# A change to a kernel

A Trainium2 kernel in raw Bass for eight cores. Each change is traced through the code before it is run; then its result is given, and at the end why.

## The inputs

From the reference program:

~~~python
D_MODEL = 1024
BATCH = 1
SEQ = 16384
DEPTH = 1
DEC_BATCH = 2
DEC_SEQ = 8192
PAST_LEN = 128
N_GROUPS = 3
WINDOWS = (128, 512, 2048)
DILATIONS = (1, 4, 16)
HEADS_PER_GROUP = 8
HEAD_DIM = 64
ATTN_WIDTH = HEADS_PER_GROUP * HEAD_DIM
QKV_WIDTH = N_GROUPS * ATTN_WIDTH
CONV_WIDTH = 512
CONV_K = 3
N_BRANCH = 2
IN_WIDTH = 3 * QKV_WIDTH + ATTN_WIDTH + 4 * CONV_WIDTH + N_BRANCH * D_MODEL
RMS_EPS = 1e-6
NEG_BIG = -1e30
kernel_name = "hybrid_dilated_attn_shortconv_encoder"
def setup_inputs(seed: int = 0) -> dict:
    key = jax.random.key(seed)
    ks = jax.random.split(key, 10)
    f32 = jnp.float32
    x_prompt = jax.random.normal(ks[0], (BATCH, SEQ, D_MODEL), f32)
    x_sample = jax.random.normal(ks[1], (DEC_BATCH, DEC_SEQ, D_MODEL), f32)
    norm_g = 1.0 + 0.02 * jax.random.normal(ks[2], (DEPTH, D_MODEL), f32)
    w_in = jax.random.normal(ks[3], (DEPTH, D_MODEL, IN_WIDTH), f32) * D_MODEL ** -0.5
    b_gate = 0.01 * jax.random.normal(ks[4], (DEPTH, N_BRANCH * D_MODEL), f32)
    conv_w = jax.random.normal(ks[5], (DEPTH, CONV_K, CONV_WIDTH), f32) * CONV_K ** -0.5
    w_attn_out = jax.random.normal(ks[6], (DEPTH, ATTN_WIDTH, D_MODEL), f32) * ATTN_WIDTH ** -0.5
    w_conv_out = jax.random.normal(ks[7], (DEPTH, CONV_WIDTH, D_MODEL), f32) * CONV_WIDTH ** -0.5
    w_o = jax.random.normal(ks[8], (DEPTH, D_MODEL, D_MODEL), f32) * D_MODEL ** -0.5
    final_g = 1.0 + 0.02 * jax.random.normal(ks[9], (D_MODEL,), f32)
    return {"x_prompt": x_prompt, "x_sample": x_sample, "norm_g": norm_g, "w_in": w_in,
            "b_gate": b_gate, "conv_w": conv_w, "w_attn_out": w_attn_out,
            "w_conv_out": w_conv_out, "w_o": w_o, "final_g": final_g}
~~~

## The kernel

This version passes the check below. Parts that the changes do not touch are left out, as marked.

~~~python
import numpy as np
import ml_dtypes
import concourse.bass as bass
import concourse.mybir as mybir
from concourse.bass_utils import run_bass_kernel_spmd
F32 = mybir.dt.float32
BF16 = mybir.dt.bfloat16
AF = mybir.ActivationFunctionType
ALU = mybir.AluOpType
NCORES = 8
D = 1024
INW = 9216
TOK_CORE = 4096
NHALF = 2
NOWN = 2048
XROWS = 6144
OWN0 = 1024
EPS = 1e-6
DIL = (1, 4, 16)
C_Q, C_K, C_V, C_ZA, C_HC, C_GB, C_GC, C_ZB, C_G = 0, 1536, 3072, 4608, 5120, 5632, 6144, 6656, 7168
X_BYTES = 84224
NT = XROWS // 128
NWS = 8
EMBED_WAIT = ("pe", "act", "dve", "pool")
VB_T = 192
def _slopes():
    n = 24
    s = 2.0 ** (-8.0 * np.arange(1, n + 1) / n)
    return s.astype(np.float32).reshape(3, 8)
def _etab():
    sl = _slopes()
    out = np.zeros((24, 128, 256), np.float32)
    off = np.arange(128).astype(np.int64)
    for t, base in enumerate((-64, 64)):
        ad = np.abs((off[:, None] + base) - off[None, :])
        valid = ad <= 64
        for g in range(3):
            for h in range(8):
                e = np.exp((-sl[g, h] * DIL[g]) * ad.astype(np.float32)).astype(np.float32)
                out[g * 8 + h, :, t * 128:(t + 1) * 128] = np.where(valid, e, 0.0)
    return out.astype(ml_dtypes.bfloat16)
def _patterns():
    idx = np.arange(128)
    p = np.zeros((128, 2, 64), np.float32)
    p[:, 0, :] = (idx < 64)[:, None]
    p[:, 1, :] = (idx >= 64)[:, None]
    return p.astype(ml_dtypes.bfloat16).reshape(128, 128)
class Res:
    __slots__ = ("ready", "free", "name")
    def __init__(self, name=""):
        self.ready = {}
        self.free = {}
        self.name = name
def _merge(dst, src):
    for k, v in src.items():
        if dst.get(k, 0) < v:
            dst[k] = v
class Eng:
    def __init__(self, name, semname, is_pe=False):
        self.name = name
        self.semname = semname
        self.count = 0
        self.waited = {}
        self.prog = []
        self.is_pe = is_pe
class View:
    def __init__(self, ap2d):
        self.t = ap2d.tensor
        self.off = ap2d.offset
        self.ps = ap2d.ap[0][0]
        self.w = ap2d.ap[1][1]
        self.base = ap2d
    def ap(self, col, dims, p0=0, npart=128):
        return bass.AP(self.t, self.off + p0 * self.ps + col, [[self.ps, npart]] + [list(d) for d in dims])
    def cols(self, c0, n, p0=0, npart=128):
        return self.ap(c0, [[1, n]], p0, npart)
class Builder:
    def __init__(self):
        self.nc = bass.Bass("TRN2", target_bir_lowering=False)
        self.engs = {
            "pe": Eng("pe", "s_pe", True),
            "act": Eng("act", "s_act"),
            "dve": Eng("dve", "s_dve"),
            "pool": Eng("pool", "s_pool"),
            "sp": Eng("sp", "s_sp"),
        }
        self.dma_counts = {}
        self.epoch = {}
        self.semnames = ["s_pe", "s_act", "s_dve", "s_pool"]
    def _waits(self, E, reads, writes, noepoch):
        waits = {} if (noepoch or E.is_pe) else dict(self.epoch)
        for r in reads:
            _merge(waits, r.ready)
# ... lines 94 to 104 left out
    def op(self, eng, fn, reads=(), writes=(), signal=True, noepoch=False):
        E = self.engs[eng]
        wl = self._waits(E, reads, writes, noepoch)
        tok = None
        if signal:
            E.count += 1
            tok = (E.semname, E.count)
        E.prog.append((wl, fn, tok, 1))
        if tok:
            for r in reads:
                if r.free.get(tok[0], 0) < tok[1]:
                    r.free[tok[0]] = tok[1]
            for w in writes:
                if w.ready.get(tok[0], 0) < tok[1]:
                    w.ready[tok[0]] = tok[1]
        return tok
    def pe_group(self, fns, reads=(), writes=()):
        E = self.engs["pe"]
        wl = self._waits(E, reads, writes, False)
        E.count += 1
        tok = (E.semname, E.count)
        n = len(fns)
        for i, fn in enumerate(fns):
            E.prog.append((wl if i == 0 else [], fn, tok if i == n - 1 else None, 1))
        for r in reads:
            if r.free.get(tok[0], 0) < tok[1]:
                r.free[tok[0]] = tok[1]
        for w in writes:
            if w.ready.get(tok[0], 0) < tok[1]:
                w.ready[tok[0]] = tok[1]
        return tok
    def dma(self, queue, semname, out, in_, reads=(), writes=(), noepoch=False):
        E = self.engs[queue]
        wl = self._waits(E, reads, writes, noepoch)
        if semname not in self.dma_counts:
            self.dma_counts[semname] = 0
            self.semnames.append(semname)
        self.dma_counts[semname] += 16
        tok = (semname, self.dma_counts[semname])
        E.prog.append((wl, lambda e: e.dma_start(out=out, in_=in_), tok, 16))
        for r in reads:
            if r.free.get(tok[0], 0) < tok[1]:
                r.free[tok[0]] = tok[1]
        for w in writes:
            if w.ready.get(tok[0], 0) < tok[1]:
                w.ready[tok[0]] = tok[1]
        return tok
    def barrier(self):
        ep = {}
        for k in ("pe", "act", "dve", "pool"):
            E = self.engs[k]
            if E.count:
                ep[E.semname] = E.count
        for s, v in self.dma_counts.items():
            ep[s] = v
        self.epoch = ep
class Buf:
    def __init__(self, view, res):
        self.v = view
        self.r = res
def build_program():
    B = Builder()
    nc = B.nc
    op, pe_group, dma = B.op, B.pe_group, B.dma
    xw = nc.dram_tensor("xw", [XROWS, D], F32, kind="ExternalInput")
    w_in = nc.dram_tensor("w_in", [INW, D], F32, kind="ExternalInput")
    w_ao = nc.dram_tensor("w_ao", [512, D], F32, kind="ExternalInput")
    w_co = nc.dram_tensor("w_co", [512, D], F32, kind="ExternalInput")
    w_o = nc.dram_tensor("w_o", [D, D], F32, kind="ExternalInput")
    gvec = nc.dram_tensor("gvec", [128, D], F32, kind="ExternalInput")
    fgvec = nc.dram_tensor("fgvec", [128, D], F32, kind="ExternalInput")
    cfp_d = nc.dram_tensor("cfp", [128, 32], F32, kind="ExternalInput")
    cbf_d = nc.dram_tensor("cbf", [128, 256], BF16, kind="ExternalInput")
    et_d = nc.dram_tensor("etab", [24 * 128, 256], BF16, kind="ExternalInput")
    y_d = nc.dram_tensor("y", [TOK_CORE, D], F32, kind="ExternalOutput")
    ga_d = nc.dram_tensor("ga_s", [4 * 128, TOK_CORE], BF16)
    gc_d = nc.dram_tensor("gc_s", [4 * 128, TOK_CORE], BF16)
    KOV = (1, 4, 16)
    GORD = (1, 2, 0)
    k_d = [nc.dram_tensor("k_s%d" % g, [128, KOV[g] * 128], BF16) for g in range(3)]
    v_d = [nc.dram_tensor("v_s%d" % g, [128, KOV[g] * VB_T], BF16) for g in range(3)]
    import contextlib
    es = contextlib.ExitStack()
    with es:
        def sb(name, shape, dt):
            return es.enter_context(nc.sbuf_tensor(name, shape, dt))
        WT = XROWS
        hnT_t = sb("hnT", [128, 8 * WT], BF16)
        wbf_t = sb("wbf", [128, NWS * 1024], BF16)
        et_t = sb("et", [128, 2 * 1536], BF16)
        X_t = sb("X", [128, X_BYTES // 2], BF16)
        cf_t = sb("cf", [128, 64], F32)
        stat_t = sb("stat", [128, 32], F32)
        cbf_t = sb("cbfs", [128, 256], BF16)
        patt_t = sb("patt", [128, 128], BF16)
        ps_t = es.enter_context(nc.psum_tensor("ps", [128, 4096], F32))
        sem = {}
        dma_sem_names = (["d_w%d" % i for i in range(NWS)] + ["d_cw%d" % i for i in range(8)]
                         + ["d_e0", "d_e1", "d_c", "d_c2", "d_gb", "d_fg", "d_wao", "d_wco", "d_g31"]
                         + ["d_xa%d" % i for i in range(6)] + ["d_x3%d" % i for i in range(6)] + ["d_y%d" % i for i in range(6)]
                         + ["d_ks%d" % i for i in range(3)] + ["d_vs%d" % i for i in range(3)]
                         + ["d_kl%d" % i for i in range(2)] + ["d_vl%d" % i for i in range(2)]
                         + ["d_ga%d" % i for i in range(2)] + ["d_gc%d" % i for i in range(2)]
                         + ["d_la%d" % i for i in range(2)] + ["d_lc%d" % i for i in range(2)]
                         + ["d_wo%d" % i for i in range(8)])
        for sname in ["s_pe", "s_act", "s_dve", "s_pool"] + dma_sem_names:
            sem[sname] = es.enter_context(nc.semaphore(sname))
        hnT = View(hnT_t[:])
        wbf = View(wbf_t[:])
        etv = View(et_t[:])
        cf = View(cf_t[:])
        stat = View(stat_t[:])
        patc = View(cbf_t[:, 0:128])
        patt = View(patt_t[:])
        ident = View(cbf_t[:, 128:256])
        XG = [Res("x%d" % i) for i in range((X_BYTES + 127) // 128)]
        def xg(boff, nbytes):
            return XG[boff // 128:(boff + nbytes + 127) // 128]
        def xr(boff, nbytes, dt):
            a = X_t[:, boff // 2:(boff + nbytes) // 2]
            if dt == F32:
                a = a.bitcast(F32)
            return View(a)
        def xb(boff, nbytes, dt):
            return Buf(xr(boff, nbytes, dt), xg(boff, nbytes))
        def bank(b, nb=1):
            return View(ps_t[:, 512 * b:512 * (b + nb)])
        def bank_bf(b):
            return View(ps_t[:, 512 * b:512 * (b + 1)].bitcast(BF16))
        R_bank = [Res("bank%d" % i) for i in range(8)]
        R_h = [Res("h%d" % i) for i in range(NT)]
        R_wbf = [Res() for _ in range(NWS)]
        R_et = [Res(), Res()]
        R_const = Res("const")
        R_cbf = Res()
        R_mh = Res()
        R_stat = [Res() for _ in range(8)]
        R_patt = Res()
        R_gad = [[Res() for _ in range(8)] for _ in range(4)]
        R_gcd = [Res() for _ in range(8)]
        R_kd = [Res() for _ in range(3)]
        R_vd = [Res() for _ in range(3)]
        def hres(a, b):
            return R_h[a // 128:(b - 1) // 128 + 1]
        xa = [xb(4096 * i, 4096, F32) for i in range(6)]
        CWX = 24576
        U_ = [xb(40960 + 2176 * i, 2064, F32) for i in range(4)]
        GZ_ = [xb(49664 + 2176 * i, 2056, F32) for i in range(4)]
        hcs_ = [xb(58368 + 2048 * i, 2048, F32) for i in range(2)]
        sz_ = [xb(62464 + 2048 * i, 2048, F32) for i in range(2)]
        ca_ = xb(66560, 2064, F32)
        gcs_ = [xb(68736 + 1152 * i, 1040, BF16) for i in range(2)]
        gb_ = xb(71040, 4096, F32)
        xn_ = [xb(75136 + 2048 * i, 2048, BF16) for i in range(4)] + [Buf(View(et_t[:, 1536:2560]), [R_et[1]])]
        QT0, KT0, VB0 = 0, 4096, 12288
        qt_ = [xb(24576 * i + QT0, 4096, BF16) for i in range(2)]
        kt_ = [xb(24576 * i + KT0, 8192, BF16) for i in range(2)]
        vb_ = [xb(24576 * i + VB0, 12288, BF16) for i in range(2)]
        vb32_ = [xr(24576 * i + VB0, 12288, F32) for i in range(2)]
        ACC0 = 49152
        acc_ = xb(ACC0, 16384, F32)
        pr_ = [xb(65536 + 2048 * i, 2048, BF16) for i in range(3)]
        rsc_ = [xb(71680 + 2048 * i, 2048, F32) for i in range(2)]
        th_ = [xb(75776 + 2048 * i, 2048, F32) for i in range(2)]
        gst_ = [xb(79872 + 1024 * i, 1024, BF16) for i in range(2)]
        wao_ = xb(0, 8192, BF16)
        wco_ = xb(8192, 8192, BF16)
        GA_ = [xb(16384, 4096, BF16), xb(24576, 4096, BF16)]
        GC_ = [xb(20480, 4096, BF16), xb(28672, 4096, BF16)]
        gx_ = [xb(o_, 2048, BF16) for o_ in (45056, 47104, 34816, 32768, 36864, 38912, 40960, 43008)]
        g31_ = xb(81920, 2048, BF16)
        R_jk = Res()
        junk_ = Buf(View(et_t[:, 2048:3072]), [R_jk])
        wo_ = [xb(49152 + 2048 * i, 2048, BF16) for i in range(8)]
        x3_ = [xb(65536 + 4096 * i, 4096, F32) for i in range(4)]
        def hf32(kt):
            a = hnT_t[:, kt * WT + 5120:kt * WT + 6144]
            return View(a.bitcast(F32))
        tga_ = [Buf(hf32(i), [Res()]) for i in range(4)]
        tgc_ = [Buf(hf32(4 + i), [Res()]) for i in range(4)]
        fgV = View(et_t[:, 0:2048].bitcast(F32))
        R_mrg = [[Res() for _ in range(8)] for _ in range(2)]
        def mrg(m, dt_):
            return hnT.cols(dt_ * WT + m * 512, 512)
        CF_HB, CF_CW, CF_FL, CF_BG, CF_MH = 0, 16, 28, 32, 48
        def load_consts():
            op("dve", lambda e: e.memset(cf.cols(CF_MH, 1), -0.5), writes=[R_mh])
            dma("sp", "d_c", View(cbf_t[:]).base, cbf_d.ap(), writes=[R_cbf])
            dma("sp", "d_c2", cf.cols(CF_CW, 32), cfp_d.ap(), writes=[R_const])
            op("dve", lambda e: e.tensor_scalar(out=cf.cols(CF_HB, 16), in0=cf.cols(CF_BG, 16), scalar1=0.5,
                                                scalar2=None, op0=ALU.mult), reads=[R_const], writes=[R_const])
            for k in range(2):
                op("dve", lambda e, k=k: e.tensor_scalar(out=patt.cols(64 * k, 64), in0=patc.cols(64 * k, 64),
                                                         scalar1=cf.cols(CF_FL + 3 * k, 1), scalar2=1.0,
                                                         op0=ALU.mult, op1=ALU.add), reads=[R_const, R_cbf], writes=[R_patt])
        def wload(sname, dst, col, res, after=()):
            dma("pool", sname, dst, bass.AP(w_in, col * D, [[D, 128], [1, D]]), reads=after, writes=res)
        wblocks = []
        for hp in range(4):
            for h in range(NHALF):
                for g in GORD:
                    for c in (C_Q, C_K, C_V):
                        wblocks.append(c + g * 512 + hp * 128)
                wblocks.append(C_ZA + hp * 128)
        for dt_ in range(4):
            wblocks.append(C_G + dt_ * 128)
            if dt_ < 3:
                wblocks.append(C_G + 1024 + dt_ * 128)
        wst = {"issued": 0, "i": 0}
        def wnext(expect_col):
            i = wst["i"]
            assert wblocks[i] == expect_col, (i, wblocks[i], expect_col)
            assert i < wst["issued"] <= i + NWS
            wst["i"] += 1
            return i % NWS
        def wahead(n):
            upto = min(wst["i"] + n, len(wblocks))
            while wst["issued"] < upto:
                i = wst["issued"]
                s = i % NWS
                wload("d_w%d" % s, wbf.cols(s * 1024, 1024), wblocks[i], [R_wbf[s]])
                wst["issued"] += 1
        def w_slot(s):
            return (lambda kt: wbf.cols(s * 1024 + kt * 128, 128)), [R_wbf[s]]
        def w_buf(b):
            return (lambda kt: b.v.cols(kt * 128, 128)), b.r
        def act_copy(out, in_, reads, writes):
            return op("act", lambda e: e.activation(out=out, in_=in_, func=AF.Copy), reads=reads, writes=writes)
        def dve_copy(out, in_, reads, writes):
            return op("dve", lambda e: e.tensor_copy(out=out, in_=in_), reads=reads, writes=writes)
        def proj_fm(bk, w, t0, n, c0=0):
            wf, wr = w
            bv = bank(bk)
            fns = []
            for kt in range(8):
                fns.append(lambda e, kt=kt: e.matmul(bv.cols(c0, n), lhsT=wf(kt), rhs=hnT.cols(kt * WT + t0, n),
                                                     start=(kt == 0), stop=(kt == 7)))
            return pe_group(fns, reads=wr + hres(t0, t0 + n), writes=[R_bank[bk]])
        stat_ctr = {"i": 0}
        def rms_stat(src, src_res, junk=junk_, eng="pool"):
# ... lines 345 to 357 left out
        def p1_stages(i, ti):
# ... lines 359 to 362 left out
            def L():
                dma("sp", xsem, xt.v.base, bass.AP(xw, ti * 128 * D, [[D, 128], [1, D]]),
                    writes=xt.r)
            def S():
                st["rstd"], st["rs"] = rms_stat(xt.v.base, xt.r, xn)
            def N():
                rstd, rs = st["rstd"], st["rs"]
                op("dve", lambda e: e.scalar_tensor_tensor(out=xn.v.base, in0=xt.v.base, scalar=rstd,
                                                           in1=gb_.v.base, op0=ALU.mult, op1=ALU.mult),
                   reads=xt.r + [rs] + R_gb, writes=xn.r)
            def T():
                pb = bank_bf(bk)
                fns = []
                for kt in range(8):
                    fns.append(lambda e, kt=kt: e.transpose(out=pb.cols(kt * 128, 128),
                                                            in_=xn.v.cols(kt * 128, 128), identity=ident.base))
                pe_group(fns, reads=xn.r + [R_cbf], writes=[R_bank[bk]])
            def E():
                cp = dve_copy if (i < 5 and i % 2) else act_copy
                cp(hnT.ap(ti * 128, [[WT, 8], [1, 128]]), bank_bf(bk).ap(0, [[128, 8], [1, 128]]),
                   [R_bank[bk]], [R_h[ti]])
            return [(0, 0, L), (3, 1, S), (3.7, 2, N), (5.3, 3, T), (5.4, 4, E)]
        order = [8, 9, 10, 11, 7] + list(range(12, 41)) + list(range(0, 7)) + list(range(41, 48))
# ... lines 386 to 396 left out
        def p1_until(t):
            while p1pos["i"] < len(p1ev) and p1ev[p1pos["i"]][0] <= t:
                p1ev[p1pos["i"]][3]()
                p1pos["i"] += 1
# ... lines 401 to 406 left out
        def conv_wload(ct, after=(), js=(0, 1, 2, 3)):
            for j in js:
                c = (C_HC, C_GC, C_ZB, C_GB)[j]
                sname, b = cwb[4 * ct + j]
                wload(sname, b.v.base, c + ct * 128, b.r, after)
        aring = {"i": 0}
        def abank():
            aring["i"] += 1
            return aring["i"] % 6
        cstep = {"i": 0}
        stores = []
        def conv_step(ct, c, mid=None, mid2=None):
            k = cstep["i"] % 2
            cstep["i"] += 1
# ... lines 421 to 423 left out
            def edge(tok, ucol):
                be = abank()
                proj_fm(be, w_hc, tok, 1, 0)
                proj_fm(be, w_gc, tok, 1, 1)
                act_copy(hcs.v.cols(0, 1), bank(be).cols(0, 1), [R_bank[be]], hcs.r)
                op("dve", lambda e: e.tensor_tensor(out=U.v.cols(ucol, 1), in0=bank(be).cols(1, 1),
                                                    in1=hcs.v.cols(0, 1), op=ALU.mult),
                   reads=[R_bank[be]] + hcs.r, writes=U.r)
# ... lines 432 to 449 left out
            if c == 7:
                edge(OWN0 + TOK_CORE, 514)
            a0 = 1 if c == 0 else 0
            n = 513 - a0 if c == 7 else 512 - a0
            cw0, cw1, cw2 = (cf.cols(CF_CW + ct * 3 + k_, 1) for k_ in range(3))
            cav = ca.v.cols(0, n)
            op("dve", lambda e: e.tensor_scalar(out=cav, in0=U.v.cols(a0 + 1, n), scalar1=cw1, scalar2=None, op0=ALU.mult),
               reads=U.r + [R_const], writes=ca.r)
            op("dve", lambda e: e.scalar_tensor_tensor(out=cav, in0=U.v.cols(a0, n), scalar=cw0, in1=cav,
# ... lines 459 to 463 left out
            if c < 7:
                dve_copy(U.v.cols(0, 2), U.v.cols(512, 2), U.r, U.r)
                dve_copy(GZ.v.cols(0, 1), GZ.v.cols(512, 1), GZ.r, GZ.r)
            o0 = 512 * c - 1 + a0
            stores.append(lambda: dma("sp", "d_gc%d" % k, bass.AP(gc_d, ct * 128 * TOK_CORE + o0, [[TOK_CORE, 128], [1, n]]),
                                      gcs.v.cols(0, n), reads=gcs.r, writes=R_gcd[max(c - 1, 0):c + 1]))
        LS, SS, NS, TS, ES = range(5)
        def pipe(events):
            for (st_, i) in events:
                first[i][st_]()
        pipe([(LS, 0)])
        conv_wload(0, (), (0,))
        load_consts()
        dma("sp", "d_gb", gb_.v.base, bass.AP(gvec, 0, [[D, 128], [1, D]]), writes=R_gb)
        pipe([(LS, i) for i in range(1, 6)])
        pipe([(SS, 0), (SS, 1), (NS, 0), (TS, 0)])
# ... lines 480 to 501 left out
                        continue
                    conv_step(ct, c)
                    stepi += 1
                    p1_until(21.5 + (stepi - 8) * 1.3)
                    stores.pop(0)()
                if sc == 3 and ct == 0:
                    wahead(3)
                if sc == 3 and ct == 1:
                    wahead(4)
        stores.pop(0)()
        p1_until(1e9)
        KTN = (17, 20, 32)
        pbank = {"i": 0}
        pb_ring = {"r": (0, 1, 4, 5)}
        def next_pbank():
            pbank["i"] += 1
            r = pb_ring["r"]
            return r[pbank["i"] % len(r)]
        units = [(hp, h, g) for hp in range(4) for h in range(NHALF) for g in GORD]
        def k_start(g, h):
            return OWN0 + NOWN * h - 64 * DIL[g]
        def proj_pieces(u, sq, sk, sv):
            hp, h, g = units[u]
            par = u % 2
            d = DIL[g]
            qt, kt, vb = qt_[par], kt_[par], vb_[par]
            nt, nov = KTN[g], KOV[g]
            nload = nov if h else 0
            pieces = []
            def vsub(t0, n):
                return xg(24576 * par + VB0 + t0 * 2 * VB_T, n * 2 * VB_T)
            def ksub(t0, n):
                return xg(24576 * par + KT0 + t0 * 256, n * 256)
            def start_piece():
                if nload:
                    dma("sp", "d_kl%d" % par, kt.v.cols(0, nload * 128), k_d[g].ap(), reads=[R_kd[g]], writes=ksub(0, nload))
                    dma("sp", "d_vl%d" % par, vb.v.cols(0, nload * VB_T), v_d[g].ap(), reads=[R_vd[g]], writes=vsub(0, nload))
                op("dve", lambda e: e.memset(vb32_[par].ap(32 + nload * VB_T // 2, [[VB_T // 2, nt - nload], [1, 32]]),
                                             1.0019378662109375), writes=vsub(nload, nt - nload))
                e0 = nt - nov if h else 0
                op("dve", lambda e: e.tensor_copy(out=vb.v.ap(64 + VB_T * e0, [[VB_T, nov], [1, 64]]),
                                                  in_=patt.ap(64 * h, [[0, nov], [1, 64]])),
                   reads=[R_patt], writes=vsub(e0, nov))
            pieces.append((0, start_piece))
            def permuted(dst, c, per):
                if g == 0:
                    return dst.v.ap(512 * c, [[1, 512]]), [[1, 512]]
                if g == 1:
                    return (dst.v.ap(128 * c, [[512, 4], [1, 128]]) if per else dst.v.ap(512 * c, [[128, 4], [1, 128]]),
                            [[1, 4], [4, 128]])
                return dst.v.ap(2048 * (c // 4) + 32 * (c % 4), [[128, 16], [1, 32]]), [[1, 16], [16, 32]]
            for c in range(4):
                def qpiece(c=c):
                    bk = next_pbank()
                    proj_fm(bk, w_slot(sq), OWN0 + NOWN * h + 512 * c, 512)
                    o, idims = permuted(qt, c, True)
                    act_copy(o, bank(bk).ap(0, idims), [R_bank[bk]], qt.r)
                pieces.append((512, qpiece))
            ks = k_start(g, h)
            def kpiece(c, n=512):
                def run():
                    bk = next_pbank()
                    off = c if g == 0 else 512 * c
                    proj_fm(bk, w_slot(sk), ks + off, n)
                    if g == 0:
                        o, idims = kt.v.ap(off, [[1, n]]), [[1, n]]
                    else:
                        o, idims = permuted(kt, c, False)
                    act_copy(o, bank(bk).ap(0, idims), [R_bank[bk]], kt.r)
                return run
            def vpiece(t0, n):
                def run():
                    bk = next_pbank()
                    bv = bank(bk)
                    fns = []
                    lo, hi = 10 ** 9, 0
                    wf, wr = w_slot(sv)
                    for tt in range(n):
                        t = t0 + tt
                        if g == 0:
                            p0 = ks + 128 * t
                        elif g == 1:
                            p0 = ks + 512 * (t // 4) + t % 4
                        else:
                            p0 = ks + 2048 * (t // 16) + t % 16
                        lo, hi = min(lo, p0), max(hi, p0 + 127 * d + 1)
                        for kk in range(8):
                            fns.append(lambda e, tt=tt, kk=kk, p0=p0: e.matmul(
                                bv.cols(tt * 128, 128), lhsT=hnT.ap(kk * WT + p0, [[d, 128]]),
                                rhs=wf(kk), start=(kk == 0), stop=(kk == 7)))
                    pe_group(fns, reads=wr + hres(lo, hi), writes=[R_bank[bk]])
                    dve_copy(vb.v.ap(t0 * VB_T, [[VB_T, n], [128, 2], [1, 64]]),
                             bv.ap(0, [[128, n], [64, 2], [1, 64]]), [R_bank[bk]], vsub(t0, n))
                return run
            if g == 0:
                if h:
                    kl = [(512, kpiece(128 + 512 * c)) for c in range(4)]
                else:
                    kl = [(512, kpiece(512 * c)) for c in range(4)] + [(128, kpiece(2048, 128))]
            else:
                kl = [(512, kpiece(c)) for c in range(nload // 4, nt // 4)]
            vl = [(128 * min(4, nt - t0), vpiece(t0, min(4, nt - t0))) for t0 in range(nload, nt, 4)]
            pieces += kl + vl
            def save_piece():
                t0 = nt - nov
                dma("sp", "d_ks%d" % g, k_d[g].ap(), kt.v.cols(t0 * 128, nov * 128), reads=ksub(t0, nov), writes=[R_kd[g]])
                dma("sp", "d_vs%d" % g, v_d[g].ap(), vb.v.cols(t0 * VB_T, nov * VB_T), reads=vsub(t0, nov), writes=[R_vd[g]])
            if h == 0:
                pieces.append((0, save_piece))
            return pieces
        obank = {"i": 0}
        prc = {"i": 0}
        def acc_res(quad):
            return xg(ACC0 + 2048 * quad, 2048) + xg(ACC0 + 8192 + 2048 * quad, 2048)
        def att_stages(u):
            hp, h, g = units[u]
            par, es_ = u % 2, hp % 2
            qt, kt, vb = qt_[par], kt_[par], vb_[par]
            items = []
            def tiles(quad, bi):
                if g == 0:
                    return 4 * quad + bi, 4 * quad + bi + 1
                if g == 1:
                    return 4 * bi + quad, 4 * (bi + 1) + quad
                return 4 * quad + bi, 16 + 4 * quad + bi
            qj = [(q_, j_) for j_ in range(2) for q_ in range(4)] if g == 1 else [(q_, j_) for q_ in range(4) for j_ in range(2)]
            for quad, j in qj:
                if True:
                    st = {}
                    def stage_a(quad=quad, j=j, st=st):
# ... lines 632 to 635 left out
                        sb_ = 2
                        fns = []
                        ta, tb = tiles(quad, 2 * j), tiles(quad, 2 * j + 1)
                        q0 = (quad * 4 + 2 * j) * 128
                        if g == 2:
                            mms = [(ta[0], 0, 0, 128), (ta[1], 128, 0, 128), (tb[0], 256, 128, 128), (tb[1], 384, 128, 128)]
                        else:
                            assert ta[1] == tb[0]
                            mms = [(ta[0], 0, 0, 128), (ta[1], 128, 0, 256), (tb[1], 384, 128, 128)]
                        for (tk, o, qo, n) in mms:
                            for hh in range(2):
                                bv = bank(sb_ + hh)
                                fns.append(lambda e, tk=tk, o=o, qo=qo, n=n, bv=bv, hh=hh: e.matmul(
                                    bv.cols(o, n), lhsT=kt.v.cols(tk * 128, 128, 64 * hh, 64),
                                    rhs=qt.v.cols(q0 + qo, n, 64 * hh, 64), start=True, stop=True))
                        pe_group(fns, reads=kt.r + qt.r, writes=[R_bank[sb_], R_bank[sb_ + 1]])
                        for hh in range(2):
                            bv = bank(sb_ + hh)
                            pres = xg(65536 + 2048 * pslot + 1024 * hh, 1024)
                            op("act", lambda e, bv=bv, hh=hh: e.activation(
                                out=prv.cols(hh * 512, 512), in_=bv.cols(0, 512), func=AF.Exp, scale=0.125),
                               reads=[R_bank[sb_ + hh]], writes=pres)
                            eoff = es_ * 1536 + (g * 2 + hh) * 256
                            op("dve", lambda e, hh=hh, eoff=eoff: e.tensor_tensor(
# ... lines 660 to 663 left out
                    def stage_b(quad=quad, j=j, st=st):
# ... lines 665 to 667 left out
                        obank["i"] += 1
                        bv = bank(ob)
                        fns = []
                        vres = []
                        for b2 in range(2):
                            for tk in tiles(quad, 2 * j + b2):
                                vres += xg(24576 * par + VB0 + tk * 2 * VB_T, 2 * VB_T)
                        ta, tb = tiles(quad, 2 * j), tiles(quad, 2 * j + 1)
                        if g == 2:
                            mms = [(ta[0], 0, 0, 128, True, False), (ta[1], 128, 0, 128, False, True),
                                   (tb[0], 256, 128, 128, True, False), (tb[1], 384, 128, 128, False, True)]
                        else:
                            mms = [(ta[1], 128, 0, 256, True, False), (ta[0], 0, 0, 128, False, False),
                                   (tb[1], 384, 128, 128, False, True)]
                        for hh in range(2):
                            for (tk, po, oo, n, st_, sp_) in mms:
                                fns.append(lambda e, tk=tk, po=po, oo=oo, n=n, st_=st_, sp_=sp_, hh=hh: e.matmul(
                                    bv.cols(hh * 256 + oo, n), lhsT=vb.v.cols(tk * VB_T + 64 * hh, 128),
                                    rhs=prv.cols(hh * 512 + po, n), start=st_, stop=sp_))
                        pe_group(fns, reads=pr_[pslot].r + vres, writes=[R_bank[ob]])
                        av_ = acc_.v
                        if g == 1:
                            act_copy(av_.ap(quad + 1024 * j, [[NOWN, 2], [4, 256]]), bv.ap(0, [[256, 2], [1, 256]]),
                                     [R_bank[ob]], acc_res(2 * j) + acc_res(2 * j + 1))
                            return
                        if g == 2:
                            av, ares = av_.ap(4 * quad + 2 * j, [[NOWN, 2], [1, 2], [16, 128]]), acc_.r
                            ov = bv.ap(0, [[256, 2], [128, 2], [1, 128]])
                        else:
                            av, ares = av_.ap(512 * quad + 256 * j, [[NOWN, 2], [1, 256]]), acc_res(quad)
                            ov = bv.ap(0, [[256, 2], [1, 256]])
                        op("dve", lambda e: e.tensor_tensor(out=av, in0=ov, in1=av, op=ALU.add),
                           reads=[R_bank[ob]] + ares, writes=ares)
                    items.append((stage_a, stage_b))
            return items
        fin_ctr = {"i": 0}
        def finalize_parts(hp, h, sza, cc):
            k = fin_ctr["i"] % 2
            fin_ctr["i"] += 1
# ... lines 707 to 711 left out
            def part0():
                act_copy(rsc.v.cols(0, 512, 0, 64), accV.cols(ca, 512, 64, 64), ares, rsc.r)
                act_copy(rsc.v.cols(0, 512, 64, 64), accV.cols(cb, 512, 0, 64), ares, rsc.r)
            def recip(q):
                op("dve", lambda e: e.reciprocal(out=rsc.v.cols(256 * q, 256), in_=rsc.v.cols(256 * q, 256)),
                   reads=rsc.r, writes=rsc.r)
            def part1():
                recip(0)
                bk = next_pbank()
                proj_fm(bk, w_slot(sza), OWN0 + NOWN * h + 512 * cc, 512)
                bv = bank(bk)
                op("act", lambda e: e.activation(out=th.v.base, in_=bv.cols(0, 512), func=AF.Tanh, scale=0.5),
                   reads=[R_bank[bk]], writes=th.r)
                op("dve", lambda e: e.scalar_tensor_tensor(out=th.v.base, in0=th.v.base, scalar=1.0,
                                                           in1=bv.cols(0, 512), op0=ALU.add, op1=ALU.mult),
                   reads=[R_bank[bk]] + th.r, writes=th.r)
            def part2():
                recip(1)
            def part3():
                op("dve", lambda e: e.tensor_tensor(out=rsc.v.cols(0, 512, 0, 64), in0=accV.cols(ca, 512, 0, 64),
                                                    in1=rsc.v.cols(0, 512, 0, 64), op=ALU.mult),
                   reads=ares + rsc.r, writes=rsc.r)
                op("dve", lambda e: e.tensor_tensor(out=rsc.v.cols(0, 512, 64, 64), in0=accV.cols(cb, 512, 64, 64),
                                                    in1=rsc.v.cols(0, 512, 64, 64), op=ALU.mult),
                   reads=ares + rsc.r, writes=rsc.r)
                op("dve", lambda e: e.scalar_tensor_tensor(
                    out=gst.v.base, in0=rsc.v.base, scalar=0.5, in1=th.v.base,
                    op0=ALU.mult, op1=ALU.mult),
                   reads=rsc.r + th.r, writes=gst.r)
                dma("sp", "d_ga%d" % k, bass.AP(ga_d, hp * 128 * TOK_CORE + NOWN * h + 512 * cc, [[TOK_CORE, 128], [1, 512]]),
                    gst.v.base, reads=gst.r, writes=[R_gad[hp][4 * h + cc]])
            return [(1, part0), (2, part1), (3, part2), (4, part3)]
        def load_etab(hp):
            es_ = hp % 2
            for g in range(3):
                src = bass.AP(et_d, (g * 8 + 2 * hp) * 128 * 256, [[256, 128], [128 * 256, 2], [1, 256]])
                dma("sp", "d_e%d" % es_, etv.ap(es_ * 1536 + g * 512, [[256, 2], [1, 256]]), src, writes=[R_et[es_]])
        slots = {}
        def take_slots(u):
            hp, h, g = units[u]
            slots[u] = tuple(wnext(c + g * 512 + hp * 128) for c in (C_Q, C_K, C_V))
            if g == 0:
                slots[("za", hp, h)] = wnext(C_ZA + hp * 128)
        def c_weights_1():
            dma("pool", "d_wao", wao_.v.ap(0, [[D, 4], [1, D]]), bass.AP(w_ao, 0, [[D, 128], [128 * D, 4], [1, D]]),
                writes=wao_.r)
            dma("pool", "d_wco", wco_.v.ap(0, [[D, 4], [1, D]]), bass.AP(w_co, 0, [[D, 128], [128 * D, 4], [1, D]]),
                writes=wco_.r)
        def c_weights_2(which):
            for i in which:
                dt_, j = 4 + i // 2, i % 2
                wload("d_cw%d" % i, gx_[i].v.base, C_G + 1024 * j + dt_ * 128, gx_[i].r)
        def c_weights_3(which):
            for dt_ in which:
                dma("pool", "d_wo%d" % dt_, wo_[dt_].v.base, bass.AP(w_o, dt_ * 128 * D, [[D, 128], [1, D]]), writes=wo_[dt_].r)
        def load_chunk(c):
            m = c % 2
            dma("sp", "d_la%d" % m, GA_[m].v.ap(0, [[512, 4], [1, 512]]),
                bass.AP(ga_d, 512 * c, [[TOK_CORE, 128], [128 * TOK_CORE, 4], [1, 512]]),
                reads=[R_gad[hp][c] for hp in range(4)], writes=GA_[m].r)
            dma("sp", "d_lc%d" % m, GC_[m].v.ap(0, [[512, 4], [1, 512]]),
                bass.AP(gc_d, 512 * c, [[TOK_CORE, 128], [128 * TOK_CORE, 4], [1, 512]]),
                reads=[R_gcd[c]], writes=GC_[m].r)
        gw0 = {}
        def gate_w(dt_, j):
            if (dt_, j) == (3, 1):
                return w_buf(g31_)
            if dt_ < 4:
                return w_slot((gw0["i"] + 2 * dt_ + j) % NWS)
            return w_buf(gx_[2 * (dt_ - 4) + j])
        def gate_mm(c, dt_, j, bk):
            k = dt_ % 4
            proj_fm(bk, gate_w(dt_, j), OWN0 + 512 * c, 512)
            t = (tga_, tgc_)[j][k]
            op("act", lambda e: e.activation(
                out=t.v.base, in_=bank(bk).cols(0, 512), func=AF.Tanh,
                bias=cf.cols(CF_HB + 8 * j + dt_, 1), scale=0.5),
               reads=[R_bank[bk], R_const], writes=t.r + R_h[40:48])
        wahead(4)
        take_slots(0)
        load_etab(0)
        for _, p in proj_pieces(0, *slots[0]):
            p()
        fin = []
        gi = [0]
        glast = [0]
        def fin_add(hp, h, cc):
            for part_, (lag, fn) in enumerate(finalize_parts(hp, h, slots[("za", hp, h)], cc)):
                at = gi[0] + lag
                if hp == 3 and h == 1:
                    at = glast[0] + 3 * (cc + 1) + part_
                fin.append((at, part_, fn))
            fin.sort(key=lambda x: x[0])
            fin_run()
        def fin_run():
            while fin and fin[0][0] <= gi[0]:
                fin.pop(0)[2]()
        prev_b = [None]
        nu = len(units)
        for u, (hp, h, g) in enumerate(units):
            if h == 1 and g == GORD[0] and hp + 1 < 4:
                load_etab(hp + 1)
            nxt = []
            wahead(4)
            last_unit = (u + 1 == nu)
            if not last_unit:
                take_slots(u + 1)
                nxt = proj_pieces(u + 1, *slots[u + 1])
            else:
                gw0["i"] = wst["i"]
                wahead(7)
                wload("d_g31", g31_.v.base, C_G + 1024 + 3 * 128, g31_.r)
                for dt_ in range(4):
                    for j in range(2):
                        def gpiece(dt_=dt_, j=j):
                            gate_mm(0, dt_, j, next_pbank())
                        nxt.append((512, gpiece))
            items = att_stages(u)
# ... lines 830 to 833 left out
            def do_b(ib):
                items[ib][1]()
                if g == 0 and ib % 2 == 1 and ib < nit - 1:
                    fin_add(hp, h, ib // 2)
            for i in range(nit):
# ... lines 839 to 853 left out
                gi[0] += 1
            def last_b(items=items, g=g, hp=hp, h=h):
                items[nit - 1][1]()
                if g == 0:
                    fin_add(hp, h, 3)
# ... lines 859 to 887 left out
        def x3_slot(i):
            return (4 + i - 30, x3t_[i - 30]) if i >= 30 else (i % 4, x3_[i % 4])
        def x3_load(i):
            s, x3b = x3_slot(i)
            dma("sp", "d_x3%d" % s, x3b.v.base, bass.AP(xw, (OWN0 + 128 * i) * D, [[D, 128], [1, D]]), writes=x3b.r)
# ... lines 893 to 945 left out
        def out_fin(i):
            rstd, rs = out_st[i]
            s, x3 = x3_slot(i)
            op("dve", lambda e: e.scalar_tensor_tensor(out=x3.v.base, in0=x3.v.base, scalar=rstd,
                                                       in1=fgV.base, op0=ALU.mult, op1=ALU.mult),
               reads=x3.r + [rs] + R_et, writes=x3.r)
            dma("sp", "d_y%d" % s, bass.AP(y_d, 128 * i * D, [[D, 128], [1, D]]), x3.v.base, reads=x3.r)
        done = {"mm": 0, "fin": 0}
        def out_tick(b0):
            i = done["mm"]
            out_mm(i, b0)
            done["mm"] += 1
            if done["fin"] < i:
                out_fin(done["fin"])
                done["fin"] += 1
            if i + 2 < 30:
                x3_load(i + 2)
# ... lines 963 to 1005 left out
        def covering(sname, c):
            return c
        engmap = {"pe": "tensor", "act": "scalar", "dve": "vector", "pool": "gpsimd", "sp": "sync"}
        with nc.Block() as block:
            def make(kind):
                E = B.engs[kind]
# ... lines 1012 to 1041 left out
_CACHE = {}
def _core_layout():
    lay = []
    for c in range(4):
        lay.append((0, 4096 * c, 16384))
    for b in range(2):
        for c in range(2):
            lay.append((1 + b, 4096 * c, 8192))
    return lay
# ... lines 1051 to 1072 left out
    for (sid, t0, S) in lay:
        xs = seqs[sid]
        xwin = np.zeros((XROWS, D), np.float32)
        lo, hi = t0 - 1024, t0 + 5120
# ... lines 1077 to 1092 left out
~~~

## The check

Each version is built for the chip and then run in the instruction-level simulator with its race detector on. The run must end, and the outputs must be finite and agree with the reference within bounds. A version can fail by a data race, a semaphore race, a deadlock, NaN or inf, wrong values, a read of memory that it has not written, or a refusal by the build. The simulator fills memory that was never written with NaN and refuses most reads of bytes that still belong to an earlier tile. The race detector takes semaphore waits and drains, with what follows from them, as order. Queue order serves between TensorE's matmuls and transposes, except in the row-tile case below; on another engine it does not order a compute instruction's write after an earlier compute instruction's read, whatever the distance. It also counts as data races, when nothing orders them, two engines on one PSUM bank and 32-partition quadrant, reads included; two matmuls from different row tiles of one tiling mode into one bank and quadrant; and two Pool instructions in which different Q7 cores both read or both write the same 16 partitions, the cores being counted from each operand's start partition. A wait on an engine's compute instruction covers its earlier compute instructions. Most reads of SBUF or PSUM bytes last written under another tensor's name are refused, padding included.

## Change 1, to the kernel above

~~~diff
--- before.py
+++ after.py
@@ -182,6 +182,7 @@
     KOV = (1, 4, 16)
     GORD = (1, 2, 0)
     k_d = [nc.dram_tensor("k_s%d" % g, [128, KOV[g] * 128], BF16) for g in range(3)]
+    v2_d = nc.dram_tensor("v2_s", [128, 48 * VB_T], BF16)
     v_d = [nc.dram_tensor("v_s%d" % g, [128, KOV[g] * VB_T], BF16) for g in range(3)]
     import contextlib
     es = contextlib.ExitStack()
@@ -200,7 +201,7 @@
         ps_t = es.enter_context(nc.psum_tensor("ps", [128, 4096], F32))
         sem = {}
         dma_sem_names = (["d_w%d" % i for i in range(NWS)] + ["d_cw%d" % i for i in range(8)]
-                         + ["d_e0", "d_e1", "d_c", "d_c2", "d_gb", "d_fg", "d_wao", "d_wco", "d_g31"]
+                         + ["d_e0", "d_e1", "d_c", "d_c2", "d_gb", "d_fg", "d_wao", "d_wco", "d_g31", "d_vs20", "d_vs21"]
                          + ["d_xa%d" % i for i in range(6)] + ["d_x3%d" % i for i in range(6)] + ["d_y%d" % i for i in range(6)]
                          + ["d_ks%d" % i for i in range(3)] + ["d_vs%d" % i for i in range(3)]
                          + ["d_kl%d" % i for i in range(2)] + ["d_vl%d" % i for i in range(2)]
@@ -273,6 +274,10 @@
         GC_ = [xb(20480, 4096, BF16), xb(28672, 4096, BF16)]
         gx_ = [xb(o_, 2048, BF16) for o_ in (45056, 47104, 34816, 32768, 36864, 38912, 40960, 43008)]
         g31_ = xb(81920, 2048, BF16)
+        vst_ = [xb(81920 + 768 * i, 768, BF16) for i in range(2)]
+        vst32 = [xr(81920 + 768 * i, 768, F32) for i in range(2)]
+        R_v2 = Res()
+        vsc = {"i": 0, "pat": None}
         R_jk = Res()
         junk_ = Buf(View(et_t[:, 2048:3072]), [R_jk])
         wo_ = [xb(49152 + 2048 * i, 2048, BF16) for i in range(8)]
@@ -299,12 +304,18 @@
                                                          op0=ALU.mult, op1=ALU.add), reads=[R_const, R_cbf], writes=[R_patt])
         def wload(sname, dst, col, res, after=()):
             dma("pool", sname, dst, bass.AP(w_in, col * D, [[D, 128], [1, D]]), reads=after, writes=res)
+        def unit_blocks(hp, g):
+            o = g * 512 + hp * 128
+            if g < 2:
+                return [C_Q + o, C_K + o, C_V + o]
+            if hp % 2:
+                return [C_Q + o, C_K + o]
+            return [C_Q + o, C_K + o, C_V + o, C_V + o + 128]
         wblocks = []
         for hp in range(4):
             for h in range(NHALF):
                 for g in GORD:
-                    for c in (C_Q, C_K, C_V):
-                        wblocks.append(c + g * 512 + hp * 128)
+                    wblocks += unit_blocks(hp, g)
                 wblocks.append(C_ZA + hp * 128)
         for dt_ in range(4):
             wblocks.append(C_G + dt_ * 128)
@@ -520,7 +531,7 @@
         units = [(hp, h, g) for hp in range(4) for h in range(NHALF) for g in GORD]
         def k_start(g, h):
             return OWN0 + NOWN * h - 64 * DIL[g]
-        def proj_pieces(u, sq, sk, sv):
+        def proj_pieces(u, sq, sk, sv=None, sv2=None):
             hp, h, g = units[u]
             par = u % 2
             d = DIL[g]
@@ -535,7 +546,12 @@
             def start_piece():
                 if nload:
                     dma("sp", "d_kl%d" % par, kt.v.cols(0, nload * 128), k_d[g].ap(), reads=[R_kd[g]], writes=ksub(0, nload))
-                    dma("sp", "d_vl%d" % par, vb.v.cols(0, nload * VB_T), v_d[g].ap(), reads=[R_vd[g]], writes=vsub(0, nload))
+                    if sv is not None:
+                        dma("sp", "d_vl%d" % par, vb.v.cols(0, nload * VB_T), v_d[g].ap(), reads=[R_vd[g]], writes=vsub(0, nload))
+                if sv is None:
+                    dma("sp", "d_vl%d" % par, vb.v.cols(0, nt * VB_T),
+                        bass.AP(v2_d, 16 * h * VB_T, [[48 * VB_T, 128], [1, nt * VB_T]]), reads=[R_v2], writes=vsub(0, nt))
+                    return
                 op("dve", lambda e: e.memset(vb32_[par].ap(32 + nload * VB_T // 2, [[VB_T // 2, nt - nload], [1, 32]]),
                                              1.0019378662109375), writes=vsub(nload, nt - nload))
                 e0 = nt - nov if h else 0
@@ -593,6 +609,45 @@
                     dve_copy(vb.v.ap(t0 * VB_T, [[VB_T, n], [128, 2], [1, 64]]),
                              bv.ap(0, [[128, n], [64, 2], [1, 64]]), [R_bank[bk]], vsub(t0, n))
                 return run
+            def vpair(t0):
+                def run():
+                    bk = next_pbank()
+                    bv = bank(bk)
+                    fns = []
+                    lo, hi = 10 ** 9, 0
+                    s0, s1 = min(sv, sv2), max(sv, sv2)
+                    oa, ob_ = (0, 128) if sv < sv2 else (128, 0)
+                    for tt in range(2):
+                        t = t0 + tt
+                        p0 = ks + 2048 * (t // 16) + t % 16
+                        lo, hi = min(lo, p0), max(hi, p0 + 127 * d + 1)
+                        for kk in range(8):
+                            fns.append(lambda e, tt=tt, kk=kk, p0=p0: e.matmul(
+                                bv.cols(tt * 256, 256), lhsT=hnT.ap(kk * WT + p0, [[d, 128]]),
+                                rhs=wbf.ap(s0 * 1024 + kk * 128, [[(s1 - s0) * 1024, 2], [1, 128]]),
+                                start=(kk == 0), stop=(kk == 7)))
+                    pe_group(fns, reads=[R_wbf[sv], R_wbf[sv2]] + hres(lo, hi), writes=[R_bank[bk]])
+                    dve_copy(vb.v.ap(t0 * VB_T, [[VB_T, 2], [128, 2], [1, 64]]),
+                             bv.ap(oa, [[256, 2], [64, 2], [1, 64]]), [R_bank[bk]], vsub(t0, 2))
+                    k = vsc["i"] % 2
+                    vsc["i"] += 1
+                    vst = vst_[k]
+                    pat = (0 if t0 < 16 else 2) if h == 0 else 1
+                    if vsc["pat"] != (hp, pat):
+                        vsc["pat"] = (hp, pat)
+                        vsc["left"] = 2
+                    if vsc["left"]:
+                        vsc["left"] -= 1
+                        if pat == 2:
+                            op("dve", lambda e: e.memset(vst32[k].ap(32, [[VB_T // 2, 2], [1, 32]]), 1.0019378662109375), writes=vst.r)
+                        else:
+                            op("dve", lambda e: e.tensor_copy(out=vst.v.ap(64, [[VB_T, 2], [1, 64]]),
+                                                              in_=patt.ap(64 * pat, [[0, 2], [1, 64]])), reads=[R_patt], writes=vst.r)
+                    dve_copy(vst.v.ap(0, [[VB_T, 2], [128, 2], [1, 64]]), bv.ap(ob_, [[256, 2], [64, 2], [1, 64]]),
+                             [R_bank[bk]], vst.r)
+                    dma("sp", "d_vs2%d" % k, bass.AP(v2_d, (16 * h + t0) * VB_T, [[48 * VB_T, 128], [1, 2 * VB_T]]),
+                        vst.v.cols(0, 2 * VB_T), reads=vst.r, writes=[R_v2])
+                return run
             if g == 0:
                 if h:
                     kl = [(512, kpiece(128 + 512 * c)) for c in range(4)]
@@ -601,11 +656,14 @@
             else:
                 kl = [(512, kpiece(c)) for c in range(nload // 4, nt // 4)]
             vl = [(128 * min(4, nt - t0), vpiece(t0, min(4, nt - t0))) for t0 in range(nload, nt, 4)]
+            if g == 2:
+                vl = [(512, vpair(t0)) for t0 in range(nload, nt, 2)] if sv is not None else []
             pieces += kl + vl
             def save_piece():
                 t0 = nt - nov
                 dma("sp", "d_ks%d" % g, k_d[g].ap(), kt.v.cols(t0 * 128, nov * 128), reads=ksub(t0, nov), writes=[R_kd[g]])
-                dma("sp", "d_vs%d" % g, v_d[g].ap(), vb.v.cols(t0 * VB_T, nov * VB_T), reads=vsub(t0, nov), writes=[R_vd[g]])
+                if sv is not None:
+                    dma("sp", "d_vs%d" % g, v_d[g].ap(), vb.v.cols(t0 * VB_T, nov * VB_T), reads=vsub(t0, nov), writes=[R_vd[g]])
             if h == 0:
                 pieces.append((0, save_piece))
             return pieces
@@ -749,7 +807,7 @@
         slots = {}
         def take_slots(u):
             hp, h, g = units[u]
-            slots[u] = tuple(wnext(c + g * 512 + hp * 128) for c in (C_Q, C_K, C_V))
+            slots[u] = tuple(wnext(col) for col in unit_blocks(hp, g))
             if g == 0:
                 slots[("za", hp, h)] = wnext(C_ZA + hp * 128)
         def c_weights_1():
~~~

### Trace

1. The hunks, in order.
- `v2_d`: new DRAM tensor [128, 48·192] bf16.
- Semaphores `d_vs20`, `d_vs21` added.
- `vst_[0]` at X bytes 81920–82688, `vst_[1]` at 82688–83456, fp32 views `vst32`, one `R_v2`, state `vsc`.
- `unit_blocks`: g==2 takes 4 weight blocks for even hp and 2 for odd hp; `wblocks` is built from it.
- `proj_pieces` gains `sv=None, sv2=None`.
- `start_piece`: with `sv is None`, one load of 32 tiles from `v2_d` on `d_vl<par>`; memset and pattern copy are skipped.
- `vpair`: 256-column matmuls over two `wbf` slots, banks from `next_pbank`, copies to `vb` and `vst`, store to `v2_d`.
- `vl` uses `vpair` for g==2, or is empty.
- `save_piece` skips the `v_d` store when `sv is None`.
- `take_slots` uses `unit_blocks`.

2. Does `assert i < wst["issued"] <= i + NWS` survive? Units run (1,2,0) per half. The first phase calls `wahead(3)` and `wahead(4)`, so issued=4 with i=0.
- `take_slots(0)` takes 0–2.
- u=0: `wahead(4)` gives issued=7; unit 1 takes 3,4,5,6, with 6<7 and 7≤3+8.
- u=1: issued=11; unit 2 takes 7,8,9 and za=10.
- u=2: issued=15; unit 3 takes 11–13.
- u=3: issued=18; unit 4 takes 14–17.
- Odd hp: 2 blocks are taken and issued stays at most i+4.
No unit takes more than 4, so the printed calls satisfy the assert. Parts of the main loop are left out (lines 830–833, 839–853, 859–887).

3. Is a za slot overwritten before `part1` is traced with it? Block 10 (za, hp0 h0) sits in slot 2, which block 18 reuses.
- u=3 issues up to 17. At u=4, i=18 and `wahead(4)` issues 18–21.
- `fin_add(hp,h,3)` comes from `last_b` of u=2, kept in `prev_b`, with lag 2 for `part1`. That falls in the 8 trips of u=3, before the start of u=4.
- za of hp0 h1 is block 21 and is reused by 29. Unit 6 takes 22–24. At u=6 i=25 and issued goes to 29, meaning blocks through 28. At u=7 i=27 and issued goes to 31. Block 29 loads at u=7, after the parts in u=6.
- za of hp1 h0 is block 30, reused by 38. u=9 (i=34) issues through 37; u=10 issues 38, again one unit after use.
- Odd hp h1: za is 39; u=12 (i=43) issues through 46, and 47 comes at u=13.
All four patterns leave the za slot alone for the whole following unit.

4. Are the projection slots live? Unit u+1's pieces are traced during u, and, the last unit's `wahead(7)` apart, `wahead` at u+1 issues at most 4 blocks past them, so the distance is under 8. `wload` has `writes=[R_wbf[s]]`, and `vpair` lists `reads=[R_wbf[sv], R_wbf[sv2]]`, so a later reload sees the PE token.

5. The end of the ring. Per half, even hp uses 11 blocks and odd hp 9, so the total is 22+18+22+18=80, equal to the earlier 8·10. `gw0["i"]` is 80 as before, and the last za is block 79, slot 7, while `wahead(7)` fills slots 0–6.

6. The paired `rhs`. V blocks are (5,6), (16,17), (45,46), (56,57), giving slots (5,6), (0,1), (5,6), (0,1). Then `s1-s0`=1, the step is 1024 elements inside the partition row, and `oa, ob_`=(0,128). Block `C_V+o+128` equals hp+1's V block. The moving operand has 2×128=256 columns, within 512.

7. PSUM accumulation. tt=0 writes columns 0–255 with kk 0..7, then tt=1 writes 256–511 with `start` at kk=0. The Trainium skill, PSUM — Partial Sum Buffer, states that a first matmul clears the written bits of the bank but not the data, and that matmuls complete in program order. The tt=0 group is finished by then, so its sums stay. Both readers of the bank are `dve_copy`, one engine, and both list `R_bank[bk]`.

8. Copy shapes. `bv.ap(0,[[256,2],[64,2],[1,64]])` goes to `vb` columns 0–63 and 128–191 of tiles t0 and t0+1. `bv.ap(128,...)` reaches column 128+256+64+63=511. The `vst` output reaches 192+128+63=383 of 384 elements. The pieces fit.

9. The middle columns 64–127 of `vst`. In the passing code, h=0 gives tiles 0–15 `patt` 0 and tiles 16–31 ones; h=1 loads 0–15 from the saved ones-tiles and gives 16–31 `patt` 64.
- hp0 h0, t0=0,2: pat 0 is new, left=2, k=0 then 1 are both written. t0=4..14 reuse them.
- t0=16,18: pat 2 memsets both, fp32 columns 32–63 and 128–159, which are bf16 64–127 and 256–319.
- h1, t0=16,18: pat 1, both buffers again. The counts 16 and 8 are even, and k alternates on every call.
- hp2 restarts because `(hp, pat)` differs.
Every byte of `vst` is written before its first store, and the patterns match.

10. `v2_d` coverage. h=0 stores tiles 0–31; h=1 stores 16+16..16+31 = 32–47. Odd hp h=0 reads 0–31, and h=1 reads 16–47: ones-tiles first, then pat 1. For token positions, h=1 tile t begins at `ks`+2048·(t//16) with `ks` 2048 higher, so global tile 16+t agrees. No unwritten tile is read.

11. Ordering around `v2_d`. The load has `reads=[R_v2]`; `ready` holds the maximum of both semaphores, 192 each after hp0 (12 stores each) and 384 after hp2. The hp2 stores have `writes=[R_v2]` and follow the loads' tokens in `free`. The write half of `_waits` is left out; the printed `op` and `dma` record `free` and `ready` for that use. hp1 h1's load is traced during u=9 and hp2's first store during u=12, so the trace order is right.

12. Can two DMAs in flight share `d_vs2k`? The Trainium skill, DMA: Bandwidth & Descriptors, warns that a shared semaphore can be filled by a later transfer. Store n+2 reads `vst[k]`, written by a `dve_copy` with `writes=vst.r`, which follows store n's token in `free`. So store n is complete at 16·m before the next one on that semaphore issues. On `d_vl<par>`, each unit still issues at most one load, and its `writes=vsub(...)` overlap the earlier load's granules.

13. Aliasing in X. 81920/128=640, so `vst_[0]` has granules 640–645 and `vst_[1]` 646–651, disjoint, ending at 83456 < 84224. `gst_` ends at 81920. First-phase `xn_[3]` spans 81280–83328 and `g31_` spans 81920–83968. All go through `xb`, sharing granule resources and the tensor name X. `g31_` loads at u=23, long after the last `vpair`, traced in u=15.

14. Removed work for odd hp. The memset, pattern copy and `vpiece` carried the write waits on `vb`; the DMA's `writes=vsub(0, nt)` now carries them, and `stage_b` reads `vres` over the same granules. `v_d[2]` is neither stored nor loaded for odd hp; for even hp it is saved at h=0 before the load at h=1. Neighbouring DVE writes to `vst` touch disjoint columns, and PSUM-source copies have a single input.

15. Weighing. No fault follows from the printed lines. The riskiest new access is the 32-tile read of `v2_d`, closed by `reads=[R_v2]` against stores with `writes=[R_v2]`; next is za slot reuse, which keeps a unit's margin. Residual risk lies in the unprinted piece scheduling and the two-run `rhs`. The forecast is a pass.

Verdict before the run: it passes the check (chance of passing: 82 in 100).

### Result

The version passed the check. It also gave the right result on a Trainium2 chip.

## Why change 1 passed

A near version failed with a data race:

~~~text
PsumBankConflict: PSUM bank conflict (core 0): Activation READ(ps) and the earlier DVE READ(ps) both use PSUM bank 1, partitions 0-31, and nothing orders them: the earlier instruction is DVE instruction #334 and engine Activation is only synchronized with DVE instructions through #331.
Prior Instruction I-3515 : DVE TensorCopy wait:S[s_pe]>=221 out=[dt.bfloat16@X_set+19200:[[42112, 128], [192, 2], [128, 2], [1, 64]]] in=[dt.float32@ps_set+512:[[4096, 128], [256, 2], [1, 128]]]  update:S[s_dve]++1
[cut]
~~~

From that version to this one:

~~~diff
--- before.py
+++ after.py
@@ -644,5 +644,5 @@
                             op("dve", lambda e: e.tensor_copy(out=vst.v.ap(64, [[VB_T, 2], [1, 64]]),
                                                               in_=patt.ap(64 * pat, [[0, 2], [1, 64]])), reads=[R_patt], writes=vst.r)
-                    act_copy(vst.v.ap(0, [[VB_T, 2], [128, 2], [1, 64]]), bv.ap(ob_, [[256, 2], [64, 2], [1, 64]]),
+                    dve_copy(vst.v.ap(0, [[VB_T, 2], [128, 2], [1, 64]]), bv.ap(ob_, [[256, 2], [64, 2], [1, 64]]),
                              [R_bank[bk]], vst.r)
                     dma("sp", "d_vs2%d" % k, bass.AP(v2_d, (16 * h + t0) * VB_T, [[48 * VB_T, 128], [1, 2 * VB_T]]),
~~~

The weakest place is in `vpair`, where one PSUM bank now has two readers: the copy to `vb` from `bv.ap(oa, ...)` and the copy to `vst` from `bv.ap(ob_, ...)`. Both name `R_bank[bk]` only as a read. The printed `_waits` merges `r.ready` for reads, and `op` puts a reader's token in `r.free`, so the second reader waits for the matmuls but not for the first reader. The change holds because both are `dve_copy`, on one engine.

The near version used `act_copy` for `vst`. In its message, I-3515 reads `ps_set+512`, bank 1, and writes `X_set+19200`: byte 38400 = 24576 + 12288 + 4·384, the `vb` copy for par 1, t0=4. The Activation read is not printed and is likely the `vst` copy, synchronized only through DVE #331, short of #334.

The rule comes from the Trainium skill, PSUM — Partial Sum Buffer: two engines on one bank and quadrant at once collide, reads against reads and disjoint columns included, and colliding readers mostly get wrong data. The message agrees with it.

The earlier kernel also reads one bank from both engines, in `edge` and `part1`. There the DVE instruction also reads `hcs.r` or `th.r`, which the Activation instruction wrote, so it waits. The two copies in `vpair` share no such buffer.

The trace in hindsight. Step 7 decided it: "Both readers of the bank are `dve_copy`, one engine", though it did not state the collision rule, and step 15 ranked the `v2_d` read and za slot reuse above this place. The block numbers, slots (5,6) and (0,1), the total of 80, semaphore values 192 and 384, and granules 640–651 recount correctly. Step 2 rested partly on left-out loop lines, step 3 on a guess about when `last_b` runs, and steps 4 and 11 to 14 on the unprinted write half of `_waits`. The pass and the right chip result settle step 15's doubts on piece scheduling and the two-run `rhs` for these inputs.

To carry over. When a change gives one PSUM bank a second reader, check the engine of each. Two engines need a wait between reads of one bank and quadrant even on disjoint columns, and a tracker that makes readers wait only on writers does not supply it through the bank alone; in `edge` and `part1` a shared buffer does.
